# A change to a kernel

A Trainium2 kernel in raw Bass. Each change is traced through the code before it is run; then its result is given, and at the end why.

## The inputs

From the reference program:

~~~python
D_MODEL = 1024
BATCH = 1
SEQ = 256
DEPTH = 2
CHUNK = 64
N_MIXERS = 2
RMS_EPS = 1e-6
SWA_WINDOW = 128
SWA_CHUNKS = SWA_WINDOW // CHUNK
A_HEADS = 16
A_KV_HEADS = 4
A_GROUP = A_HEADS // A_KV_HEADS
A_HEAD_DIM = 64
A_Q_DIM = A_HEADS * A_HEAD_DIM
A_KV_DIM = A_KV_HEADS * A_HEAD_DIM
A_QKV_DIM = A_Q_DIM + 2 * A_KV_DIM
B_QK_HEADS = 8
B_V_HEADS = 16
B_HEAD_DIM = 128
B_QK_DIM = B_QK_HEADS * B_HEAD_DIM
B_V_DIM = B_V_HEADS * B_HEAD_DIM
B_CONV_DIM = 2 * B_QK_DIM + B_V_DIM
B_IN_DIM = B_CONV_DIM + B_V_DIM + 2 * B_V_HEADS
CONV_WIDTH = 4
D_FF_DENSE = 2816
N_EXPERTS = 8
TOP_K = 2
D_FF_EXPERT = 3584
kernel_name = 'hybrid_swa_sink_gdn_moe_trunk'
_drawn_inputs = setup_inputs
def setup_inputs(seed: int = 0) -> dict:
    key = jax.random.key(seed)
    ks = jax.random.split(key, 24)
    n_a = (DEPTH + 1) // 2
    n_b = DEPTH // 2
    f32 = jnp.float32
    def w(k, shape, fan_in):
        return jax.random.normal(k, shape, f32) * (fan_in ** -0.5)
    dt = jnp.exp(jax.random.uniform(ks[9], (n_b, B_V_HEADS), f32, np.log(1e-3), np.log(1e-1)))
    return {
        'x': jax.random.normal(ks[0], (BATCH, SEQ, D_MODEL), f32),
        'norm_g': 1.0 + 0.02 * jax.random.normal(ks[1], (DEPTH, 2, D_MODEL), f32),
        'final_norm_g': 1.0 + 0.02 * jax.random.normal(ks[2], (D_MODEL,), f32),
        'attn_w_qkv': w(ks[3], (n_a, D_MODEL, A_QKV_DIM), D_MODEL),
        'attn_b_qkv': 0.02 * jax.random.normal(ks[4], (n_a, A_QKV_DIM), f32),
        'attn_sinks': 0.5 * jax.random.normal(ks[5], (n_a, A_HEADS), f32),
        'attn_w_o': w(ks[6], (n_a, A_Q_DIM, D_MODEL), A_Q_DIM),
        'dn_w_in': w(ks[7], (n_b, D_MODEL, B_IN_DIM), D_MODEL),
        'dn_conv_w': w(ks[8], (n_b, CONV_WIDTH, B_CONV_DIM), CONV_WIDTH),
        'dn_a_log': jnp.log(jax.random.uniform(ks[10], (n_b, B_V_HEADS), f32, 1.0, 16.0)),
        'dn_dt_bias': dt + jnp.log(-jnp.expm1(-dt)),
        'dn_norm_g': 1.0 + 0.02 * jax.random.normal(ks[11], (n_b, B_HEAD_DIM), f32),
        'dn_w_o': w(ks[12], (n_b, B_V_DIM, D_MODEL), B_V_DIM),
        'ffn_w_gate': w(ks[13], (n_a, D_MODEL, D_FF_DENSE), D_MODEL),
        'ffn_w_up': w(ks[14], (n_a, D_MODEL, D_FF_DENSE), D_MODEL),
        'ffn_w_down': w(ks[15], (n_a, D_FF_DENSE, D_MODEL), D_FF_DENSE),
        'moe_w_router': w(ks[16], (n_b, D_MODEL, N_EXPERTS), D_MODEL),
        'moe_w_gate': w(ks[17], (n_b, N_EXPERTS, D_MODEL, D_FF_EXPERT), D_MODEL),
        'moe_w_up': w(ks[18], (n_b, N_EXPERTS, D_MODEL, D_FF_EXPERT), D_MODEL),
        'moe_w_down': w(ks[19], (n_b, N_EXPERTS, D_FF_EXPERT, D_MODEL), D_FF_EXPERT),
    }
def setup_inputs(seed=0):
    import zlib
    import numpy as np
    out = dict(_drawn_inputs(seed))
    spreads = {}
    factors = {}
    for name, (base, spread) in spreads.items():
        noise = np.random.default_rng([zlib.crc32(name.encode()), seed]).standard_normal(out[name].shape)
        drawn = base * np.exp(spread * noise) if base else spread * noise
        out[name] = jnp.asarray(drawn.astype(out[name].dtype))
    for name, factor in factors.items():
        out[name] = (out[name] * factor).astype(out[name].dtype)
    return out
~~~

## The kernel

This version passes the check below. Parts that the changes do not touch are left out, as marked.

~~~python
from contextlib import ExitStack
import numpy as np
import concourse.bass as bass
from concourse import mybir
ALU = mybir.AluOpType
ACT = mybir.ActivationFunctionType
F32 = mybir.dt.float32
F32R = mybir.dt.float32r
I32 = mybir.dt.int32
U32 = mybir.dt.uint32
AX_X = mybir.AxisListType.X
P = 128
SEQ = 256
TB = SEQ // P
# ... lines 15 to 23 left out
QK_DIM, V_DIM, BH = 1024, 2048, 128
# ... lines 25 to 29 left out
NE = 8
FFE = 3584
ECH = 4
TILE, TILES = 32, 3
SLOTS = TILE * TILES
PASSES = -(-SEQ // SLOTS)
TURNS = PASSES * NE
BIG = 1e30
PANEL = 2048
# ... lines 39 to 41 left out
def table():
# ... lines 43 to 52 left out
    parts["iota32"] = j % TILE + 0 * i
    parts["dump"] = np.where(j < TILES, 4 * (2 * SEQ + TILE * j + i % TILE), 0) + i // TILE
# ... lines 55 to 60 left out
def alibi():
    slope = np.exp2(-8.0 * np.arange(1, HEADS + 1, dtype=np.float32) / HEADS)
    dist = np.abs(np.arange(CHUNK)[:, None] + CHUNK - np.arange(2 * CHUNK)[None, :]).astype(np.float32)
    a = -(slope.reshape(PAIRS, 2, 1, 1) * dist).transpose(1, 2, 0, 3).reshape(P, PAIRS, 2 * CHUNK)
    first = a.copy()
    first[:, :, :CHUNK] = -BIG
    return np.ascontiguousarray(np.stack([first, a]).astype(np.float32).reshape(2, P, PAIRS * P))
def trunk(nc, x, norm_g, final_norm_g, w_qkv, b_qkv, sinks, w_o, w_in, conv_w, a_log, dt_bias, dn_norm_g,
          dn_w_o, f_gate, f_up, f_down, w_router, e_gate, e_up, e_down, tab, ali, out):
    sems = {}
# ... lines 71 to 76 stand in the diff
        return nc.alloc_sbuf_tensor_at(name, [parts, n], dt, offset=base + int(kb * KB))
    raw = at("raw", RAW * PANEL, 0)
    whi = at("whi", SPLIT * PANEL, 48, F32R)
    wlo = at("wlo", SPLIT * PANEL, 72, F32R)
    ring = [at(f"ring{n}", PANEL, kb) for n, kb in enumerate((96, 104, 24, 32, 40, 0, 8, 16, 48, 72, 56, 80, 64, 88))]
    xhi = at("xhi", 2048, 96, F32R)
    xlo = at("xlo", 2048, 104, F32R)
    X = at("X", TB * D, 112)[:, :].rearrange("p (b d) -> p b d", b=TB)
    tabs = at("tabs", 10 * P, 120)
    par = at("par", 964, 128)
    S = at("S", GH * BH, 131.875)[:, :].rearrange("p (h d) -> p h d", h=GH)
# ... lines 88 to 129 left out
    sel32 = at("sel32", TB * P, W0 + 21)[:, :].rearrange("p (b s) -> p b s", b=TB)
    picked = at("picked", D, W0 + 16)
    rowcol = at("rowcol", 4, W0 + 30.125)
    next_rows = at("next_rows", 2 * TILES, W0 + 30.25, I32)
    gather_rows = next_rows[:, TILES:2 * TILES]
    scatter_rows = at("scatter_rows", TILES, W0 + 30.3125, I32)
    dest = at("dest", TB * TURNS, W0 + 30.5)[:, :].rearrange("p (b e) -> p b e", b=TB)
    tilerow = at("tilerow", TB * TURNS * 2 * TILES, W0 + 30.75)[:, :].rearrange("p (b e t) -> p b e t", b=TB, t=2 * TILES)
    over1, over2, pos32 = (at(n_, TB * (TURNS + 1), W0 + kb)[:, :].rearrange("p (b e) -> p b e", b=TB)
                           for n_, kb in (("over1", 32), ("over2", 32.25), ("pos32", 32.5)))
# ... lines 140 to 142 left out
    xg = xg_rows[:, :].rearrange("p (t k s) -> p t k s", t=TILES, k=KT)
    ylast = at("ylast", TILES * 256, W0 + 26)
    yrow = at("yrow", TILES * 256, W0 + 33)
    zeros = at("zeros", D, W0 + 0)
    chosen = at("chosen", 2 * TB * D, W0 + 0)[:, :].rearrange("p (k b d) -> p k b d", k=2, b=TB)
    esil = at("esil", TILES * 512, W0 + 36)[:, :].rearrange("p (t c) -> p t c", t=TILES)
    ehid = at("ehid", TILES * 256, W0 + 57)
    ehT = [at(f"ehT{n}", TILES * 256, W0 + 60 + 3 * n) for n in range(2)]
    selr = at("selr", TB * TILES * P, W0 + 54)[:, :].rearrange("p (b t s) -> p b t s", b=TB, t=TILES)
    selTr = at("selTr", TB * TILES * P, W0 + 66)
    late = at("late", 2 * P, W0 + 70)
    iota32, dump = late[:, 0:P], late[:, P:P + 2 * TILES]
# ... lines 155 to 176 left out
    pos = small(TB * (TURNS + 1)).rearrange("p (b e) -> p b e", b=TB)
# ... lines 178 to 183 left out
    own, earlier = ranks[:, 0:3 * NE], ranks[:, 3 * NE:6 * NE]
# ... lines 185 to 192 left out
    with ExitStack() as ctx:
        def sem(name):
            if name not in sems:
                sems[name] = ctx.enter_context(nc.semaphore(name))
            return sems[name]
# ... lines 198 to 203 left out
        def wide(w, n0):
            for half in range(2):
                panels.append((w[half * 512:half * 512 + 512, n0:n0 + 512].rearrange("(k p) n -> p k n", p=P), 4))
        def narrow(w, n0):
            panels.append((w[:, n0:n0 + 256].rearrange("(k p) n -> p k n", p=P), 8))
# ... lines 209 to 211 left out
        for n0 in QKV_COLS:
            wide(w_qkv, n0)
# ... lines 214 to 226 left out
        def project_panel(g, m):
# ... lines 228 to 230 left out
            else:
                n0, half = 2 * QK_DIM + m // 4 * V_DIM + g * 512, m % 2
                panels.append((w_in[half * 512:half * 512 + 512, n0:n0 + 512].rearrange("(k p) n -> p k n", p=P), 4))
# ... lines 234 to 248 left out
        P_MOE = len(panels)
        EP = FFE // 256 * 3
        assert EP % RING == 0 and P_MOE % RAW == 3 and P_MOE % SPLIT == 0
        HEAD = 8
        B_MOE = P_MOE + HEAD
        AHEAD_OF_LOOP = RING - HEAD
        dense_landed = [16 * len(range(n, P_MOE, RAW)) for n in range(RAW)] + list(LANDED_ONCE)
        def expert_slot(n):
            return ring[(n - P_MOE) % RING]
        def expert_landed(n, done):
            r = n - P_MOE
            return landed[r % RING], done * (16 * EP // RING) + (dense_landed[r % RING] + 16 * (r // RING + 1))
# ... lines 261 to 264 left out
        class Split:
            def __init__(self, one):
                self.one, self.n = one, 0
            def upto(self, n):
                while self.n <= min(n, P_MOE - 1):
                    self.one(self.n, self.n)
                    self.n += 1
        def last_turn(engine):
            again = engine.value_load(npass[0:1, 0:1], min_val=0, max_val=PASSES - 1)
            return again * NE + (NE - 1)
        FILLED = ((2, 3, 4, 5, 6, 7, 7, 8, 9, 10, 11, 12, 12, 12), (2, 3, 4, 5, 6, 8, 9, 10, 11, 12, 13, 14, 15, 16),
                  (2, 3, 4, 5, 6, 8, 9, 10, 11, 12, 13, 14, 15, 16), (0, 0, 1, 2, 3, 4, 4, 4, 4, 4, 4, 4, 4, 4))
        AHEAD = ((4, 5, 6, 6, 7, 7, 8, 8, 9, 9), (4, 5, 6, 7, 8, 8, 9, 9, 10, 11), (4, 5, 6, 7, 8, 8, 9, 9, 10, 11),
                 (3, 3, 4, 4, 4, 4, 4, 4, 4, 4))
        LAST_BANKS = (6, 7, 0, 1, 2, 3, 4, 5)
        def of_blocks(t, lv, odd):
            if odd is None:
                return t.rearrange("p n (g c) -> p n g c", c=1 << lv)
            return t.rearrange("p n (g two c) -> p n g two c", two=2, c=1 << lv)[:, :, :, odd, :]
        def conv_src(t):
            return bank[(4, 5, 2, 3)[t // 2]][:, t % 2 * SEQ:(t % 2 + 1) * SEQ]
        def tap(g, t, w):
            tile = (2 * g + t) if t < 2 else (8 + 2 * g + t - 2) if t < 4 else (16 + 4 * g + t - 4)
            return convw_v[:, w, tile:tile + 1]
        def group_part(g):
            return oall[g % 2]
# ... lines 291 to 299 left out
        def _(sp):
# ... lines 301 to 306 left out
            def panel(n, src, free):
                if free is not None:
                    sp.wait_ge(lo_ready, free)
                k = src.shape[1]
                if n == 0:
                    sp.dma_start(raw[:, 0:PANEL // 2].rearrange("p (k n) -> p k n", k=2), src[:, 0:2, :])\
                        .then_inc(first_half_landed, 16)
                    sp.dma_start(raw[:, PANEL // 2:PANEL].rearrange("p (k n) -> p k n", k=2), src[:, 2:4, :])\
                        .then_inc(landed[0], 16)
                    return
                sp.dma_start(slot(raw, n, RAW).rearrange("p (k n) -> p k n", k=k), src).then_inc(landed[n % RAW], 16)
            def upto(n0, n1):
                for n in range(n0, n1):
# ... lines 320 to 331 left out
            sp.wait_ge(sem("x_ready"), 2)
# ... lines 333 to 335 left out
            upto(P_FFN + 3, P_MOE)
# ... lines 337 to 339 left out
            def expert_panel(n, src):
                sp.dma_start(expert_slot(n)[:, :].rearrange("p (k n) -> p k n", k=src.shape[1]), src)\
                    .then_inc(landed[(n - P_MOE) % RING], 16)
            def in_rows(w, e, c, i):
                n, width = (4, 512) if c == ECH - 1 else (2, 1024)
                s_ = w[bass.ds(e, 1), :, c * 1024:c * 1024 + width].rearrange("a (p k) n -> p (a k) n", k=KT)
                return s_[:, n * i:n * i + n, :]
            down_rows = e_down.rearrange("e r n -> (e r) n")
            def head():
                for i in range(RING):
                    if i < 2:
                        sp.wait_ge(panel_used, PROJ[GROUPS - 1, 5] + 1)
                    elif i < 8:
                        sp.wait_ge(lo_ready, P_MOE - 6 + i - 2 + 1)
                    else:
                        sp.wait_ge(panel_used, P_MOE - 3 + (i - 8) // 2 + 1)
                    expert_panel(P_MOE + i, in_rows((e_gate, e_up)[i % 2], 0, i // 8, i % 8 // 2))
            def body(e, it, following):
                def panel_of(i, src):
                    sp.wait_ge(panel_used, it * EP + (B_MOE + i - RING + 1))
                    expert_panel(B_MOE + i, src)
                def gate_up(c, e_, at_, first, end):
                    for j in range(first, end):
                        panel_of(at_ + j, in_rows((e_gate, e_up)[j % 2], e_, c, j // 2))
                def down(c, at_):
                    n = 4 if c == ECH - 1 else 8
                    s_ = down_rows[bass.ds(e * FFE + c * 1024, n * P), :].rearrange("(p k) n -> p k n", k=n)
                    for i in range(n // 2):
                        panel_of(at_ + i, s_[:, 2 * i:2 * i + 2, :])
                gate_up(1, e, G1, AHEAD_OF_LOOP, 8)
                down(0, D0)
                gate_up(2, e, G2, 0, 8)
                down(1, D1)
                gate_up(3, e, G3, 0, 4)
                down(2, D2)
                if following is not None:
                    gate_up(0, following, GN, 0, 8)
                    down(3, D3)
                    gate_up(1, following, EP + G1, 0, AHEAD_OF_LOOP)
                else:
                    down(3, D3_LAST)
# ... lines 381 to 383 left out
            with sp.Fori(0, final) as it:
                e, following = sp.snap(it % NE), sp.snap((it + 1) % NE)
                body(e, it, following)
            body(NE - 1, final, None)
# ... lines 388 to 394 left out
        def _(pool):
            pool.memset(halfneg, -0.5).then_inc(sem("pool_const"), 1)
            pool.wait_ge(sem("pool_const"), 1)
            def rsqrt(dst, src, n, asked, count, scale):
                pool.wait_ge(sem(asked), count)
                pool.tensor_scalar(src, src, scale, EPS, ALU.mult, ALU.add).then_inc(sem("mean_ready"), 1)
                powers[0] += 1
                pool.wait_ge(sem("mean_ready"), powers[0])
                pool.tensor_tensor(dst, src, halfneg[:, 0:n], ALU.pow).then_inc(sem("rs_ready"), 1)
# ... lines 404 to 418 left out
            pool.wait_ge(sem("x_ready"), 2)
# ... lines 420 to 427 left out
            def scaled(g, src0, dst, fac):
                for b in range(TB):
# ... lines 430 to 432 left out
                    d_ = dst[:, 4 * b:4 * b + 4, :].rearrange("p (k r) f -> p k r f", r=2)
# ... lines 434 to 471 left out
            def body(it, last):
                pool.wait_ge(sem("yrow_ready"), it + 1)
                pool.wait_ge(sem("scatter_rows_ready"), it + 1)
                pool.wait_ge(sem("pool_const"), it * 2 + 2)
                pool.tensor_tensor(rowcol[:, 3:4], halfneg[:, 0:1], halfneg[:, 1:2], ALU.mult).then_inc(sem("pool_const"), 1)
                for t in range(TILES):
                    pool.indirect_dma_start(y_rows.rearrange("r (q c) -> (r q) c", q=4),
                                            bass.IndirectOffsetOnAxis(ap=scatter_rows[:, t:t + 1].bitcast(U32), axis=0),
                                            yrow[:, t * 256:(t + 1) * 256], None).then_inc(sem("y_stored"), 16)
                if not last:
                    pool.wait_ge(sem("numbers_read"), it + 2)
                    pool.wait_ge(sem("pool_const"), it * 2 + 3)
                    pool.tensor_tensor(rowcol[:, 3:4], halfneg[:, 0:1], halfneg[:, 1:2], ALU.mult).then_inc(sem("pool_const"), 1)
                    for t in range(TILES):
                        pool.indirect_dma_start(picked[:, t * 256:(t + 1) * 256], None, h2_rows.rearrange("r (q c) -> (r q) c", q=4),
                                                bass.IndirectOffsetOnAxis(ap=gather_rows[:, t:t + 1].bitcast(U32), axis=0))\
                            .then_inc(sem("rows_gathered"), 16)
            pool.wait_ge(sem("npass_ready"), 1)
            final = last_turn(pool)
            with pool.Fori(0, final) as it:
                body(it, False)
            body(final, True)
# ... lines 494 to 499 left out
        def _(act):
# ... lines 501 to 505 left out
            def hi(n, v):
# ... lines 507 to 509 left out
                if v == 0:
                    act.copy(whi[:, PANEL // 2:PANEL], raw[:, PANEL // 2:PANEL]).then_inc(hi_ready, 1)
                    return
                act.copy(slot(whi, n, SPLIT), slot(raw, n, RAW)).then_inc(hi_ready, 1)
# ... lines 514 to 530 left out
            act.copy(whi[:, 0:PANEL // 2], raw[:, 0:PANEL // 2]).then_inc(sem("first_half_hi"), 1)
# ... lines 532 to 537 left out
            act.copy(vsh[HD:P, 0, :], qkv[0:HD, 0, QKV - 256:])
            act.copy(vsh[0:HD, 1, :], qkv[HD:P, 0, QKV - 256:])
            act.copy(vsh[HD:P, 1, :], qkv[0:HD, 1, QKV - 256:]).then_inc(sem("vsh_ready"), 1)
            hi_panels.upto(4)
            def heads_sb(f0, f1, step):
                for f in range(f0, f1, step):
                    act.wait_ge(sem("head_psum"), f + 1)
                    act.copy(head_dst(f), head_src(f)).then_inc(sem("head_sb"), 1)
# ... lines 546 to 558 left out
            def probs_T(n):
# ... lines 560 to 562 left out
                for h in range(2):
                    i = act.copy(pT[:, 4 * h:4 * h + 4, :], bank[h].rearrange("p (j c) -> p j c", j=4))
                i.then_inc(sem("pT_ready"), 1)
            def attended_hi(n):
                act.wait_ge(sem("oT_psum"), n + 1)
                o_ = bank[2 + n % 2].rearrange("p (j t) -> p j t", j=PAIRS)
                act.copy(xhi[:, :].rearrange("p (j t) -> p j t", j=PAIRS)[:, :, n * CHUNK:(n + 1) * CHUNK], o_)\
# ... lines 570 to 587 left out
            for c in range(FCH + 1):
                if c < FCH:
# ... lines 590 to 592 left out
                    for b in range(TB):
                        i = act.activation(sil[:, b * 256:b * 256 + 256], bank[b][:, 0:256], ACT.Silu, scale=rs[:, b:b + 1])
# ... lines 595 to 597 left out
                    act.copy(hhi[:, :], bank[2]).then_inc(sem("hhi_ready"), 1)
# ... lines 599 to 601 left out
            act.copy(hhi[:, 0:256], wba[:, :]).then_inc(sem("wba_hi"), 1)
# ... lines 603 to 605 left out
            act.copy(hid[0:2 * VH, 0:SEQ], bank[4][0:2 * VH, 0:SEQ]).then_inc(sem("baT_ready"), 1)
# ... lines 607 to 616 left out
            def gate_sums():
                act.wait_ge(sem("gates_psum"), 3)
                act.activation(egc, bank[5][:, 0:32], ACT.Exp)
                act.copy(gc, bank[5][:, 0:32]).then_inc(sem("gate_act"), 1)
# ... lines 621 to 629 left out
            def outputs_hi(g):
                for f in range(2):
                    act.wait_ge(sem("on_psum"), 2 * g + f + 1)
                    act.copy(onhi[:, f * 512:(f + 1) * 512], bank[f]).then_inc(sem("onhi_ready"), 1)
# ... lines 634 to 640 left out
            for g in range(GROUPS):
# ... lines 642 to 649 left out
                act.activation(group_part(g), group_part(g), ACT.Silu).then_inc(sem("z_ready"), 1)
# ... lines 651 to 655 left out
                act.activation(cvall[:, 0:4, :], cvall[:, 0:4, :], ACT.Silu).then_inc(sem("convs_ready"), 1)
# ... lines 657 to 661 left out
                for b in range(TB):
                    i = act.copy(qk[:, 4 * b:4 * b + 4, :], four(4 + b))
                i.then_inc(sem("qk_ready"), 1)
                act.wait_ge(sem("conv_ready"), 2 * g + 2)
                act.activation(cvall[:, 4:8, :], cvall[:, 4:8, :], ACT.Silu).then_inc(sem("convs_ready"), 1)
# ... lines 667 to 672 left out
                for b in range(TB):
                    i = act.copy(qkT[:, 4 * b:4 * b + 4, :], four(b))
                i.then_inc(sem("qkT_ready"), 1)
                act.wait_ge(sem("qdT_psum"), g + 1)
                for b in range(TB):
                    i = act.copy(qdecT[:, 4 * b:4 * b + 4, :], four(4 + b))
                i.then_inc(sem("qdT_ready"), 1)
                ahead(2)
                for lv in range(1, LEVELS):
                    u = g * (LEVELS - 1) + lv - 1
                    if lv < LEVELS - 1:
                        for q in range(2):
                            act.wait_ge(*((sem("TT_ready"), 4 * (u - 1) + 2 * q + 2) if lv > 1 else (sem("TT0_ready"), 2 * g + 2)))
                            for b in range(TB):
                                n_ = slice(4 * b + 2 * q, 4 * b + 2 * q + 2)
                                i = act.copy(of_blocks(Ec[:, n_, :], lv, None), of_blocks(TT[:, n_, :], lv, 0))
                            i.then_inc(sem("Ec_ready"), 1)
                    for q in range(2):
                        act.wait_ge(sem("T_psum"), 2 * u + q + 1)
                        act.copy(Tc[:, 2 * q:2 * q + 2, :], bank[q][:, 0:256].rearrange("p (h f) -> p h f", h=2))\
# ... lines 693 to 697 left out
                for b in range(TB):
                    i = act.copy(wT[:, 4 * b:4 * b + 4, :], four(4 + b))
                i.then_inc(sem("wT_ready"), 1)
                for b in range(TB):
                    act.wait_ge(sem("v_psum"), g * TB + b + 1)
                    act.copy(vnew, bank[2].rearrange("p (h d) -> p h d", h=GH)).then_inc(sem("v_ready"), 1)
# ... lines 704 to 707 left out
                    i.then_inc(sem("sq_ready"), 1)
                    if b == 0:
                        ahead(9)
            outputs_hi(GROUPS - 1)
            hi_panels.upto(P_MOE - 1)
            for j in range(4):
                act.wait_ge(sem("hT_psum"), 13 + j)
                act.copy(hTf[:, 2 * j:2 * j + 2, :], bank[j].rearrange("p (k t) -> p k t", k=2)).then_inc(sem("hTf_ready"), 1)
# ... lines 716 to 725 stand in the diff
                    act.copy(picked[:, h * 512:(h + 1) * 512], bank[6 + h]).then_inc(sem("picked_ready"), 1)
            def gathered_sb():
                for h in range(2):
                    act.wait_ge(sem("gath_psum"), h + 1)
                    rows_ = bank[6 + h].rearrange("p (k s) -> p k s", k=4)[:, :, 0:SLOTS]
                    act.copy(xg[:, :, 4 * h:4 * h + 4, :].rearrange("p t k i -> p k t i"),
# ... lines 732 to 743 stand in the diff
                    act.copy(selTr[:, 0:512], bank[6])
                    act.copy(selTr[:, 512:768], bank[7][:, 0:256]).then_inc(sem("selT_ready"), 1)
                silu(used(G2 + 8), True)
                silu(used(G3 + 4), False)
                if last:
                    return
                silu(used(GN + 8), True)
            act.wait_ge(sem("route_dve"), 1)
# ... lines 752 to 758 stand in the diff
                body(it, False)
            body(final, True)
            output_row(final * EP + (P_MOE + EP), ylast, "ylast_ready")
            act.wait_ge(sem("last_added"), 4)
            act.activation(squares[:, 0, :], X[:, 0, :], ACT.Square, accum_out=ms[:, 0:1]).then_inc(sem("last_square_ready"), 1)
        @block.vector
        def _(dve):
            chain = [0]
# ... lines 767 to 770 left out
            def lo(n, v):
                if v == 0:
                    h_ = slice(0, PANEL // 2)
                    dve.wait_ge(sem("first_half_hi"), 1)
                    dve.tensor_tensor(wlo[:, h_], raw[:, h_], whi[:, h_].bitcast(F32), ALU.subtract)\
                        .then_inc(sem("first_half_lo"), 1)
                    h_ = slice(PANEL // 2, PANEL)
                    dve.wait_ge(hi_ready, 1)
                    dve.tensor_tensor(wlo[:, h_], raw[:, h_], whi[:, h_].bitcast(F32), ALU.subtract).then_inc(lo_ready, 1)
# ... lines 780 to 793 left out
            def add_y(used, nth):
                for h in range(2):
                    dve.wait_ge(*((panel_used, used) if h else (sem("half_rows"), nth)))
# ... lines 797 to 799 left out
                    i.then_inc(sem("x_ready"), 1)
# ... lines 801 to 935 left out
            def add_outputs(g, h, first_bank):
                dve.wait_ge(panel_used, WO[g, h] + 1)
                for b in range(TB):
                    s_ = X[:, b, h * 512:(h + 1) * 512]
                    i = dve.tensor_tensor(s_, s_, bank[first_bank(b, h)], ALU.add)
# ... lines 941 to 1045 left out
                    dve.wait_ge(sem("zg_ready"), g + 1)
                    dve.tensor_tensor(z_, z_, otmp[b][:, :], ALU.mult).then_inc(sem("o_done"), 1)
                    if b == 0:
                        ahead(9)
            outputs_lo(GROUPS - 1)
            lo_panels.upto(P_MOE - 1)
            for h in range(2):
                add_outputs(GROUPS - 1, h, lambda b, h: 4 + 2 * b + h).then_inc(sem("x_ready"), 1)
            dve.wait_ge(sem("x_ready"), 6)
# ... lines 1055 to 1063 stand in the diff
                dve.scalar_tensor_tensor(out=H3[:, b, :], in0=X[:, b, :], scalar=rs[:, b:b + 1], in1=gain3[:, :],
                                         op0=ALU.mult, op1=ALU.mult).then_inc(sem("h2_ready"), 1)
# ... lines 1066 to 1072 stand in the diff
                dve.wait_ge(sem("esil_ready"), u + 1)
                if earlier_:
# ... lines 1075 to 1081 stand in the diff
            def select(turn):
                for b in range(TB):
                    i = dve.tensor_scalar(sel[:, b, :], tb_("iota"), pos[:, b, bass.ds(turn, 1)], None, ALU.is_equal)
                return i
            def select32(turn):
                for b in range(TB):
                    i = dve.tensor_scalar(sel32[:, b, :], iota32, pos32[:, b, bass.ds(turn, 1)], None, ALU.is_equal)
                return i
            def select_last(turn):
                for b in range(TB):
                    for t in range(TILES):
                        i = dve.tensor_scalar(selr[:, b, t, :], iota32, float(TILE * t), pos[:, b, bass.ds(turn, 1)],
# ... lines 1094 to 1102 left out
            def body(it, last):
                if last:
                    select_last(it)
                hidden(it * ECH + 1, False, True)
                if not last:
                    dve.wait_ge(sem("numbers_read"), it + 1)
                    select32(it + 1).then_inc(sem("sel_ready"), 1)
                hidden(it * ECH + 2, True, True)
                if not last:
# ... lines 1112 to 1118 stand in the diff
                    for t in range(TILES):
                        i = dve.transpose(xg[:, t, :, :], picked[:, t * 256:(t + 1) * 256].rearrange("p (j k) -> p k j", k=KT))
                    i.then_inc(sem("xg_ready"), 2)
                if last:
# ... lines 1123 to 1131 stand in the diff
            for b in range(TB):
                i = dve.tensor_copy(lg[:, b * NE:(b + 1) * NE], bank[6 + b][:, 0:NE])
            link(i)
            topu = topi.bitcast(U32)
            for b in range(TB):
                i = dve.max(top[:, b * NE:(b + 1) * NE], lg[:, b * NE:(b + 1) * NE])
            link(i)
            for b in range(TB):
                i = dve.max_index(topu[:, b * NE:(b + 1) * NE], top[:, b * NE:(b + 1) * NE], lg[:, b * NE:(b + 1) * NE])
# ... lines 1141 to 1164 left out
            dve.tensor_scalar(pos[:, :, TURNS:], pos[:, :, 0:1], -float(PASSES * SLOTS), None, ALU.add)
# ... lines 1166 to 1171 left out
            dve.tensor_scalar(over1, pos, TILE - 0.5, 1.0, ALU.is_gt, ALU.mult)
            link(dve.tensor_scalar(over2, pos, 2 * TILE - 0.5, 1.0, ALU.is_gt, ALU.mult))
            link(dve.scalar_tensor_tensor(out=pos32, in0=over1, scalar=-float(TILE), in1=pos, op0=ALU.mult, op1=ALU.add))
            link(dve.scalar_tensor_tensor(out=pos32, in0=over2, scalar=-float(TILE), in1=pos32, op0=ALU.mult, op1=ALU.add))
# ... lines 1176 to 1186 left out
            link(dve.scalar_tensor_tensor(out=dest, in0=dest, scalar=-2.0 * SEQ, in1=pos[:, :, 0:TURNS],
                                          op0=ALU.add, op1=ALU.subtract))
            lists = ((0, dest), (TILES, rowcol[:, 0:TB].unsqueeze(2).broadcast_to([P, TB, TURNS])))
            for t, rows_ in lists:
                dve.tensor_tensor(tilerow[:, :, :, t + 1], rows_, over1[:, :, 0:TURNS], ALU.mult)
                i = dve.tensor_tensor(tilerow[:, :, :, t + 2], rows_, over2[:, :, 0:TURNS], ALU.mult)
            link(i)
            for t, rows_ in lists:
                i = dve.tensor_tensor(tilerow[:, :, :, t], rows_, tilerow[:, :, :, t + 1], ALU.subtract)
            link(i)
            for t, rows_ in lists:
                i = dve.tensor_tensor(tilerow[:, :, :, t + 1], tilerow[:, :, :, t + 1], tilerow[:, :, :, t + 2], ALU.subtract)
            link(i)
            link(dve.tensor_copy(scatter_rows[:, :], dump[:, 0:TILES]))
# ... lines 1201 to 1203 left out
            link(dve.reciprocal(gt[:, 0:2], gt[:, 0:2]))
            link(dve.tensor_tensor(gt[:, 2:4], gt[:, 0:2], e2[:, 0:2], ALU.mult))
            for b in range(TB):
                e_ = slice(b * NE + NE - 1, b * NE + NE)
                i = dve.tensor_scalar(cmb[:, b:b + 1], oh1[:, e_], gt[:, b:b + 1], None, ALU.mult)
            link(i)
            for b in range(TB):
                e_ = slice(b * NE + NE - 1, b * NE + NE)
# ... lines 1212 to 1219 stand in the diff
                body(it, False)
            body(final, True)
            for b in range(TB):
                for q in range(4):
                    dve.wait_ge(sem("last_comb_psum"), 4 * b + q + 1)
                    s_ = X[:, b, q * 256:(q + 1) * 256]
                    dve.scalar_tensor_tensor(out=s_, in0=bank[LAST_BANKS[4 * b + q]][:, 0:256], scalar=cmb[:, b:b + 1], in1=s_,
                                             op0=ALU.mult, op1=ALU.add).then_inc(sem("last_added"), 1)
# ... lines 1228 to 1237 left out
        def _(pe):
# ... lines 1239 to 1278 left out
            def row_half(n, b, lhs, first, last):
                use(n)
                for k in range(2):
                    for h in range(2):
                        i = triple(bank[4 + 2 * b + h], *lhs(k, b), n, slice(k * 1024 + h * 512, k * 1024 + (h + 1) * 512),
                                   first and k == 0, last and k == 1)
# ... lines 1285 to 1294 left out
            def row_panel(n, lhs, first, last):
                for b in range(TB):
                    i = row_half(n, b, lhs, first, last)
                i.then_inc(panel_used, 1)
                return n + 1
            def transposed(h_, norm):
                for j in range(4):
# ... lines 1302 to 1304 left out
                        pe.wait_ge(sem("x_ready"), 2 * (norm - 1) + j // 2 + 1)
                    for kk in range(2):
                        for b in range(TB):
                            k = 2 * j + kk
                            i = pe.transpose(bank[j][:, kk * SEQ + b * P:kk * SEQ + (b + 1) * P],
                                             h_[:, b, k * P:(k + 1) * P], ident)
                    i.then_inc(sem("hT_psum"), 1)
            def keep_clock(count, o_):
                for _ in range(count):
# ... lines 1314 to 1342 left out
            def scores(n_, j0, j1):
                if n_ >= 2:
                    pe.wait_ge(sem("score_sb"), n_ - 1)
                for j in range(j0, j1):
                    o_ = bank[6 - 2 * (n_ % 2) + j // 4][:, j % 4 * P:(j % 4 + 1) * P]
                    i = pe.matmul(o_, qT[:, n_, 2 * j:2 * j + 2, :].rearrange("p h q -> p (h q)"),
                                  kT[:, j // 2, n_ * CHUNK:n_ * CHUNK + P], start=True, stop=True)
# ... lines 1350 to 1503 left out
            for g in range(GROUPS):
                done = [0]
                def filling(place):
                    for k in range(done[0], FILLED[g][place]):
# ... lines 1508 to 1515 left out
                    done[0] = max(done[0], FILLED[g][place])
                for half in range(2):
                    pe.wait_ge(sem(("prj_qk_ready", "prj_v_ready")[half]), g + 1)
                    for t in range(4 * half, 4 * half + 4):
                        src = (group_part(g), prj_v)[half]
                        for b in range(TB):
                            i = pe.transpose(conv_src(t)[:, b * P:(b + 1) * P], src[:, b, t % 4 * P:(t % 4 + 1) * P], ident)
# ... lines 1523 to 1651 left out
                    i = pe.matmul(bank[6 + b][:, 0:NE], hTf[:, k, b * P:(b + 1) * P], wr[:, k * NE:(k + 1) * NE],
                                  start=k == 0, stop=k == KT - 1)
            i.then_inc(sem("gates_psum"), 1)
            keep_clock(13, bank[1])
            pe.wait_ge(sem("masks_ready"), 1)
            pe.matmul(bank[0][:, 0:3 * NE], tb_("tri"), own, start=True, stop=False)
            pe.matmul(bank[0][:, 0:3 * NE], tb_("ones"), earlier, start=False, stop=True).then_inc(sem("gates_psum"), 1)
            keep_clock(8, bank[1])
            pe.wait_ge(sem("h2lo_ready"), TB)
# ... lines 1661 to 1667 stand in the diff
                    for n in (n0 + 2 * i, n0 + 2 * i + 1):
                        pe.wait_ge(*expert_landed(n, done))
                        w.append(expert_slot(n)[:, :].rearrange("p (k s h c) -> p k s h c", k=k_, s=2, h=2))
                    for k in range(k_):
# ... lines 1672 to 1678 stand in the diff
            def down(n0, done, u, even, m0, m1, wide_, first, last):
                pe.wait_ge(sem("ehT_ready"), u + 1)
                eT = ehT[0 if even else 1]
                for m in range(m0, m1):
                    n = n0 + m
                    pe.wait_ge(*expert_landed(n, done))
                    w = expert_slot(n)
                    for k in range(2):
                        for t in range(TILES):
# ... lines 1688 to 1701 stand in the diff
                pe.wait_ge(sem("sel_ready"), tokens + 1)
                for h in range(2):
                    s_ = slice(h * 512, (h + 1) * 512)
                    for b in range(TB):
                        pe.matmul(bank[6 + h], sel[:, b, :], h2hi[:, b, s_], start=b == 0, stop=False)
                        i = pe.matmul(bank[6 + h], sel[:, b, :], h2lo[:, b, s_], start=False, stop=b == TB - 1)
                    i.then_inc(sem("pick_psum"), 1)
            def gather():
                by_block = picked[:, :].rearrange("p (r k) -> p k r", k=KT)
                for h in range(2):
                    pe.wait_ge(sem("picked_ready"), 2)
# ... lines 1713 to 1720 stand in the diff
                if last:
                    pe.wait_ge(sem("selr_ready"), 1)
                    for t in range(TILES):
                        for b in range(TB):
                            k = t * TB + b
                            i = pe.transpose(bank[6 + k // 4][:, k % 4 * P:(k % 4 + 1) * P], selr[:, b, t, :], ident)
                    i.then_inc(sem("selT_psum"), 1)
                down(B_MOE + D0, it, it * ECH, True, 3, 4, True, False, False)
                if last:
                    pe.wait_ge(sem("selT_ready"), 1)
                hidden_done(it * ECH + 1)
                gate_up(B_MOE + G2, it, 0, 8)
# ... lines 1733 to 1739 stand in the diff
                hidden_done(it * ECH + 2)
                gate_up(B_MOE + G3, it, 0, 4, False)
                down(B_MOE + D2, it, it * ECH + 2, True, 0, 4, True, False, False)
                if not last:
                    pe.wait_ge(sem("xg_ready"), it * 2 + 4)
                hidden_done(it * ECH + 3)
# ... lines 1746 to 1766 stand in the diff
            pe.wait_ge(sem("ylast_ready"), 1)
            for b in range(TB):
                for q in range(4):
                    p_ = slice(TILE * q, TILE * (q + 1))
                    for t in range(TILES):
                        i = pe.matmul(bank[LAST_BANKS[4 * b + q]][:, 0:256], selTr[p_, (t * TB + b) * P:(t * TB + b + 1) * P],
                                      ylast[p_, t * 256:(t + 1) * 256], start=t == 0, stop=t == TILES - 1)
                    i.then_inc(sem("last_comb_psum"), 1)
# ... lines 1775 to 1796 left out
~~~

## The check

Each version is built for the chip and then run in the instruction-level simulator with its race detector on. The run must end, and the outputs must be finite and agree with the reference within bounds. A version can fail by a data race, a semaphore race, a deadlock, NaN or inf, wrong values, a read of memory that it has not written, or a refusal by the build. The simulator fills memory that was never written with NaN and refuses most reads of bytes that still belong to an earlier tile. The race detector takes semaphore waits and drains, with what follows from them, as order. Queue order serves between TensorE's matmuls and transposes, except in the row-tile case below; on another engine it does not order a compute instruction's write after an earlier compute instruction's read, whatever the distance. It also counts as data races, when nothing orders them, two engines on one PSUM bank and 32-partition quadrant, reads included; two matmuls from different row tiles of one tiling mode into one bank and quadrant; and two Pool instructions in which different Q7 cores both read or both write the same 16 partitions, the cores being counted from each operand's start partition. A wait on an engine's compute instruction covers its earlier compute instructions. Most reads of SBUF or PSUM bytes last written under another tensor's name are refused, padding included.

## Change 1, to the kernel above

~~~diff
--- before.py
+++ after.py
@@ -71,6 +71,7 @@
     psum = nc.alloc_psum_tensor("banks", [P, 8 * 512], F32)
     bank = [psum[:, n * 512:(n + 1) * 512] for n in range(8)]
     products = psum[:, 0:TILES * 512].rearrange("p (t c) -> p t c", t=TILES)
+    first_products = psum[:, 5 * 512:(5 + TILES) * 512].rearrange("p (t c) -> p t c", t=TILES)
     base = (nc.sbuf_base + 63) // 64 * 64
     KB = 1024
     def at(name, n, kb, dt=F32, parts=P):
@@ -716,10 +717,10 @@
             for b in range(TB):
                 act.wait_ge(sem("h2_ready"), b + 1)
                 act.copy(h2hi[:, b, :], H3[:, b, :]).then_inc(sem("h2hi_ready"), 1)
-            def silu(used, wide_):
+            def silu(used, wide_, src=products):
                 n_ = 512 if wide_ else 256
                 act.wait_ge(panel_used, used)
-                act.activation(esil[64:P, :, 0:n_], products[0:64, :, 0:n_], ACT.Silu).then_inc(sem("esil_ready"), 1)
+                act.activation(esil[64:P, :, 0:n_], src[0:64, :, 0:n_], ACT.Silu).then_inc(sem("esil_ready"), 1)
             def picked_rows(done):
                 for h in range(2):
                     act.wait_ge(sem("pick_psum"), done + (h + 1))
@@ -732,12 +733,13 @@
                              rows_.rearrange("p k (t i) -> p k t i", t=TILES)).then_inc(sem("xg_ready"), 1)
             def output_row(used, dst, name):
                 act.wait_ge(panel_used, used)
-                act.copy(dst[:, 0:512], bank[4])
-                act.copy(dst[:, 512:768], bank[5][:, 0:256]).then_inc(sem(name), 1)
+                act.copy(dst[:, 0:512], bank[3])
+                act.copy(dst[:, 512:768], bank[4][:, 0:256]).then_inc(sem(name), 1)
             def body(it, last):
                 def used(i):
                     return it * EP + (B_MOE + i)
                 output_row(used(0), yrow, "yrow_ready")
+                act.wait_ge(sem("ehid_ready"), it * ECH + 1)
                 silu(used(G1 + 8), True)
                 if last:
                     act.wait_ge(sem("selT_psum"), 1)
@@ -752,7 +754,7 @@
             act.activation(e2[:, 0:2], e2[:, 0:2], ACT.Exp).then_inc(sem("route_act"), 1)
             picked_rows(0)
             gathered_sb()
-            silu(P_MOE + 8, True)
+            silu(P_MOE + 8, True, first_products)
             act.wait_ge(sem("npass_ready"), 1)
             final = last_turn(act)
             with act.Fori(0, final) as it:
@@ -1055,9 +1057,6 @@
             for b in range(TB):
                 i = dve.tensor_tensor_reduce(H3[:, b, :], X[:, b, :], X[:, b, :], 1.0, 0.0, ALU.mult, ALU.add, ms[:, b:b + 1])
             i.then_inc(sem("ms_ready"), 1)
-            for h in range(2):
-                i = dve.memset(bank[4 + h], 0.0)
-            i.then_inc(sem("zeroed"), 1)
             dve.wait_ge(gain_loaded, 16)
             dve.wait_ge(sem("rs_ready"), 4 + 3 * GROUPS)
             for b in range(TB):
@@ -1066,7 +1065,7 @@
             def h2_low(b):
                 dve.wait_ge(sem("h2hi_ready"), b + 1)
                 dve.tensor_tensor(h2lo[:, b, :], H3[:, b, :], h2hi[:, b, :].bitcast(F32), ALU.subtract).then_inc(sem("h2lo_ready"), 1)
-            def hidden(u, even, wide_, earlier_=True):
+            def hidden(u, even, wide_, earlier_=True, src=products):
                 k_, n_ = (8, 512) if wide_ else (4, 256)
                 by_row = lambda t, s: t[64:P, :, s * n_ // 2:(s + 1) * n_ // 2].rearrange("p t (j k) -> p t k j", k=k_)
                 eT = ehT[0 if even else 1]
@@ -1075,7 +1074,7 @@
                     dve.wait_ge(sem("ehT_ready"), u)
                 for s in range(2):
                     i = dve.tensor_tensor(ehid[64 * s:64 * s + 64, 0:TILES * n_ // 2].rearrange("p (t k j) -> p t k j", t=TILES, k=k_),
-                                          by_row(products, s), by_row(esil, s), ALU.mult)
+                                          by_row(src, s), by_row(esil, s), ALU.mult)
                 i.then_inc(sem("ehid_ready"), 1)
                 dve.wait_ge(sem("ehid_ready"), u + 1)
                 dve.transpose(eT[:, 0:TILES * n_ // 2], ehid[:, 0:TILES * n_ // 2]).then_inc(sem("ehT_ready"), 1)
@@ -1112,7 +1111,7 @@
                     dve.wait_ge(sem("y_stored"), it * 48 + 112)
                     dve.tensor_copy(scatter_rows[:, :], next_rows[:, 0:TILES]).then_inc(sem("scatter_rows_ready"), 1)
                     dve.wait_ge(sem("scatter_rows_ready"), it + 2)
-                    next_turn_rows(it + 1, it + 2).then_inc(sem("numbers_read"), 1)
+                    next_turn_rows(it + 1, it + 2, bank[6]).then_inc(sem("numbers_read"), 1)
                 hidden(it * ECH + 3, False, False)
                 if not last:
                     dve.wait_ge(sem("rows_gathered"), it * 16 * TILES + 16 * TILES + 16)
@@ -1123,9 +1122,9 @@
                     add_chosen()
                     return
                 hidden(it * ECH + 4, True, True)
-            def next_turn_rows(turn, count):
+            def next_turn_rows(turn, count, numbers):
                 dve.wait_ge(sem("numbers_psum"), count)
-                e_ = bank[6][:, 0:TURNS * 2 * TILES].rearrange("p (e t) -> p e t", t=2 * TILES)[:, bass.ds(turn, 1), :]
+                e_ = numbers[:, 0:TURNS * 2 * TILES].rearrange("p (e t) -> p e t", t=2 * TILES)[:, bass.ds(turn, 1), :]
                 return dve.scalar_tensor_tensor(out=next_rows[:, :].unsqueeze(1), in0=e_, scalar=4.0, in1=dump.unsqueeze(1),
                                                 op0=ALU.mult, op1=ALU.add)
             dve.wait_ge(sem("gates_psum"), 4)
@@ -1212,8 +1211,8 @@
                 i = dve.scalar_tensor_tensor(out=cmb[:, b:b + 1], in0=oh2[:, e_], scalar=gt[:, 2 + b:3 + b], in1=cmb[:, b:b + 1],
                                              op0=ALU.mult, op1=ALU.add)
             link(i)
-            next_turn_rows(0, 1).then_inc(sem("numbers_read"), 1)
-            hidden(0, True, True, False)
+            next_turn_rows(0, 1, bank[0]).then_inc(sem("numbers_read"), 1)
+            hidden(0, True, True, False, first_products)
             dve.wait_ge(sem("npass_ready"), 1)
             final = last_turn(dve)
             with dve.Fori(0, final) as it:
@@ -1661,7 +1660,7 @@
             def token_tile(first, t, q, width):
                 at_ = t * width
                 return bank[first + at_ // 512][TILE * q:TILE * (q + 1), at_ % 512:at_ % 512 + width]
-            def gate_up(n0, done, first, end, wide_=True):
+            def gate_up(n0, done, first, end, wide_=True, first_bank=0):
                 k_, n_ = (2, 512) if wide_ else (4, 256)
                 for i in range(first // 2, end // 2):
                     w = []
@@ -1672,7 +1671,7 @@
                         kt = k_ * i + k
                         for t in range(TILES):
                             for q in range(4):
-                                last = pe.matmul(bank[t][TILE * q:TILE * (q + 1), 0:n_].rearrange("p (s c) -> p s c", s=2),
+                                last = pe.matmul(bank[first_bank + t][TILE * q:TILE * (q + 1), 0:n_].rearrange("p (s c) -> p s c", s=2),
                                                  xg[:, t, kt, :], w[q // 2][:, k, :, q % 2, :],
                                                  start=kt == 0, stop=kt == KT - 1)
                     last.then_inc(panel_used, 2)
@@ -1688,14 +1687,14 @@
                             h_ = (t * (8 if wide_ else 4) + 2 * m + k) * TILE
                             for q in range(4):
                                 at_ = k * 1024 + q * 256
-                                i = pe.matmul(token_tile(4, t, q, 256), eT[:, h_:h_ + TILE], w[:, at_:at_ + 256],
+                                i = pe.matmul(token_tile(3, t, q, 256), eT[:, h_:h_ + TILE], w[:, at_:at_ + 256],
                                               start=first and m == 0 and k == 0 and t % 2 == 0, stop=last and m == m1 - 1 and k == 1, skip_group_check=t % 2 == 1)
                     i.then_inc(panel_used, 1)
             def hidden_done(u):
                 pe.wait_ge(sem("ehid_ready"), u + 1)
-            def row_numbers():
-                for b in range(TB):
-                    i = pe.matmul(bank[6][:, 0:TURNS * 2 * TILES], sel32[:, b, :], tilerow[:, b, :, :].rearrange("p e t -> p (e t)"),
+            def row_numbers(numbers):
+                for b in range(TB):
+                    i = pe.matmul(numbers[:, 0:TURNS * 2 * TILES], sel32[:, b, :], tilerow[:, b, :, :].rearrange("p e t -> p (e t)"),
                                   start=b == 0, stop=b == TB - 1)
                 i.then_inc(sem("numbers_psum"), 1)
             def pick(tokens):
@@ -1713,8 +1712,9 @@
                     for k in range(4):
                         i = pe.transpose(bank[6 + h][:, k * P:(k + 1) * P], by_block[:, 4 * h + k], ident)
                     i.then_inc(sem("gath_psum"), 1)
-            def body(it, last):
-                hidden_done(it * ECH)
+            def body(it, last, first=False):
+                if not first:
+                    hidden_done(it * ECH)
                 gate_up(B_MOE + G1, it, 0, 8)
                 pe.wait_ge(sem("yrow_ready"), it + 1)
                 down(B_MOE + D0, it, it * ECH, True, 0, 3, True, True, False)
@@ -1733,7 +1733,7 @@
                 pe.wait_ge(sem("ehT_ready"), it * ECH + 2)
                 if not last:
                     pe.wait_ge(sem("sel_ready"), it + 2)
-                    row_numbers()
+                    row_numbers(bank[6])
                 down(B_MOE + D1, it, it * ECH + 1, False, 0, 4, True, False, False)
                 if not last:
                     pe.wait_ge(sem("numbers_read"), it + 2)
@@ -1746,21 +1746,20 @@
                 if not last:
                     gate_up(B_MOE + GN, it, 0, 8)
                 down(B_MOE + (D3_LAST if last else D3), it, it * ECH + 3, False, 0, 2, False, False, True)
-            pe.wait_ge(sem("zeroed"), 1)
             pick(0)
             keep_clock(4, bank[1])
             gather()
             keep_clock(6, bank[1])
             pe.wait_ge(sem("xg_ready"), 2)
-            gate_up(P_MOE, 0, 0, 4)
+            gate_up(P_MOE, 0, 0, 4, True, 5)
             pe.wait_ge(sem("scatter_rows_ready"), 1)
-            row_numbers()
-            gate_up(P_MOE, 0, 4, 8)
+            row_numbers(bank[0])
+            gate_up(P_MOE, 0, 4, 8, True, 5)
             pe.wait_ge(sem("numbers_read"), 1)
             pe.wait_ge(sem("npass_ready"), 1)
             final = last_turn(pe)
             for it in range(NE - 2):
-                body(it, False)
+                body(it, False, it == 0)
             with pe.Fori(NE - 2, final) as it:
                 body(it, False)
             body(final, True)
~~~

### Trace

1. The diff, hunk by hunk.
   - Adds `first_products`, columns 2560 to 4095 of `psum`: banks 5, 6, 7.
   - `silu` takes a source, by default `products` (banks 0 to 2).
   - `output_row` reads banks 3 and 4 instead of 4 and 5. The ACT `body` adds a wait on `ehid_ready >= it*ECH+1`.
   - ACT's first `silu` reads `first_products`.
   - The DVE memset of banks 4 and 5, with `zeroed`, goes.
   - `hidden` takes a source.
   - `next_turn_rows` takes its bank: 6 in the body, 0 for the first call. The first `hidden` reads `first_products`.
   - `gate_up` takes `first_bank`.
   - `down` writes from bank 3. `row_numbers` takes its bank.
   - PE's `body` skips `hidden_done(0)` on the first turn.
   - PE's prologue drops the `zeroed` wait, puts the first products at bank 5 and the first numbers in bank 0.

2. Shapes. 5 + TILES = 8, so the view ends at 8*512, the end of `psum`. `bank[first_bank + t]` gives 5, 6, 7, and `token_tile(3, t, q, 256)` gives bank 3 columns 0 and 256, then bank 4 column 0. `output_row` copies 512 and 256 columns from the same places. Numbers take 3*8*6 = 144 columns if PASSES is 3 (ceil(256/96)), inside one bank. ACT and DVE may read PSUM, and the operands keep their partitions. No shape fault.

3. Are banks 6 and 7 free when the first `gate_up` starts? `pick(0)` and `gather()` fill them; ACT copies them to `picked` and `xg`. The two `gathered_sb` copies each add 1 to `xg_ready`, and PE waits for 2 before the first product. Bank 5 was last read by DVE's `add_outputs`. PE waits `h2lo_ready >= TB`, which DVE raises later on its own stream, and a wait covers its earlier instructions. Closed for all three.

4. The removed `zeroed` wait stood before `pick(0)`, and also stood for DVE's reads of banks 4 to 7. The `h2lo_ready` wait covers the output additions. The router logits in banks 6 and 7 are read before DVE's later chain makes `sel`, and `pick` waits `sel_ready >= 1`. The masks wait, `masks_ready`, also lies after the logits in the data. No write of PE lost its order here.

5. Bank 0 for the first numbers. Its earlier content is the rank sums, `bank[0][:, 0:3*NE]`, read by DVE to form `pos`. PE waits `scatter_rows_ready >= 1`; the copy into `scatter_rows` follows `pos`, `over1` and `tilerow` through `link`. The exact increment is among the left-out lines, but printed data dependence puts the rank read first. ACT's `hTf` copy from bank 0 precedes the router matmuls. PE then writes numbers in bank 0 while banks 5 to 7 hold half-finished groups: the Trainium skill's PSUM page has `first_mm` clear bits only in its own bank and quadrants, so those sums survive.

6. Bank 0 next becomes a G1 product. DVE reads it in `next_turn_rows(0, 1, bank[0]).then_inc(sem("numbers_read"), 1)`, and PE has `pe.wait_ge(sem("numbers_read"), 1)` before any `body`. Closed. Bank 1 held only clock-keeping matmuls of PE, and bank 2 an `hTf` source already consumed.

7. Turn 0 without `hidden_done(0)`. PE writes G1 into banks 0 to 2 while ACT reads 5 to 7 at partitions 0 to 63, and DVE reads them at 64 to 127. Disjoint banks from PE; disjoint quadrants between ACT and DVE. `xg` is only read. Does anything reuse 5 to 7 too early? `down` of D0 waits `ehT_ready >= 1`, raised after DVE's products for u = 0, which themselves waited `esil_ready >= 1`. Every later `pick`, number or transpose in bank 6 or 7 follows on PE. Ordered.

8. `esil` lost a guard: formerly PE's wait kept G1 from finishing before DVE had read `esil`. Could ACT overwrite it at turn 0? ACT now waits `ehid_ready >= 0*4+1 = 1`, the increment of `hidden(0)`, whose multiplies read `esil`. At it = 1 it is 5, from `hidden(4)`, and at a middle turn, 5, it is 21, from `hidden(20)`. At the final turn it is final*4+1, from the previous body's last call. Overwriting cannot occur.

9. Can that added wait close a cycle? `hidden(0)` needs `esil_ready >= 1`, from ACT's earlier prologue, and `panel_used = P_MOE+8` needs only loaded panels and `numbers_psum`. DVE's `numbers_psum >= 1` is given halfway. ACT's `output_row` precedes the new wait, so PE's `yrow_ready >= 1` does not hang on it. DVE goes on to `hidden(1)`, which needs ACT, whose added wait needs only the finished `hidden(0)`. No cycle; one engine raises `ehid_ready`.

10. `output_row` at it = 0 waits `panel_used >= B_MOE = P_MOE+8` and reads banks 3 and 4 before any `down`. The removed memset had made banks 4 and 5 zero. What is there now? Bank 3 holds the j = 3 transposes, kk and b covering columns 0 to 511 on all partitions; bank 4 holds the last output projection, b = 0, h = 0, 512 columns. Both are written, finite, and in the same `banks` tensor.

11. Where does that stale `yrow` go? Pool scatters it by `scatter_rows`, which is `dump[:, 0:TILES]` at turn 0: quarter rows 4*(512+32t+i%32)+i//32, that is rows 512 to 607. Token rows are below 2*SEQ = 512, as `dest` with its -2.0*SEQ offset on top of `dump` implies. Rows of the dump area therefore hold nonzero numbers. Would a choice of the last expert gather one expecting zero? The combining lines are left out, but a `zeros` tile exists and row numbers for real choices lie under 512. Nothing printed reads the dump area.

12. Order on banks 3 and 4. ACT's first read follows DVE's `add_outputs` on bank 4 through PE's `h2lo_ready` wait and `panel_used`; bank 3 was read by ACT itself. PE's `down` waits `yrow_ready >= it+1`. Middle turn: `output_row(used(0))` waits for all of D3 and the next panels, as the counts are unchanged.

13. Accumulation without the memset. At m = 0, k = 0, t = 0 has start True in each quadrant of bank 3, clearing the whole bank's bits there. t = 1 has start False, finds clear bits in columns 256 to 511, and overwrites. t = 2 starts bank 4. `first=True` recurs at D0 each turn, so stale bits never add. Correct.

14. End. The comb uses `LAST_BANKS` 6, 7, 0 to 5. PE waits `ylast_ready`, which covers ACT's reads of 3 and 4; DVE's reads of 0 to 2 precede the last `ehT_ready`. In turns with `row_numbers(bank[6])`, DVE reads bank 6 as before. The four row tiles q write four different banks per b.

15. Weighing: no fault is found. The riskiest new access is the turn-0 G1 product and `silu` over `esil` with `hidden_done(0)` gone, closed by `act.wait_ge(sem("ehid_ready"), it * ECH + 1)`. Some doubt remains over the stale rows in the dump area. The forecast is a pass.

Verdict before the run: it passes the check (chance of passing: 88 in 100).

### Result

The version passed the check. It also gave the right result on a Trainium2 chip.

## Why change 1 passed

A near version failed with a data race:

~~~text
PsumBankConflict: PSUM bank conflict (core 0): PE WRITE(banks) and the earlier DVE WRITE(banks) both use PSUM bank 3, partitions 0-31, and nothing orders them: the earlier instruction is DVE instruction #573 and engine PE is only synchronized with DVE instructions through #568.
Prior Instruction I-3064 : DVE Memset out=[dt.float32@banks_set+1536:[[4096, 128], [1, 512]]] mode=Const constant=0 
[cut]
~~~

From that version to this one:

~~~diff
--- before.py
+++ after.py
@@ -278,5 +278,5 @@
         AHEAD = ((4, 5, 6, 6, 7, 7, 8, 8, 9, 9), (4, 5, 6, 7, 8, 8, 9, 9, 10, 11), (4, 5, 6, 7, 8, 8, 9, 9, 10, 11),
                  (3, 3, 4, 4, 4, 4, 4, 4, 4, 4))
-        LAST_BANKS = (6, 7, 5, 0, 1, 2, 3, 4)
+        LAST_BANKS = (6, 7, 0, 1, 2, 3, 4, 5)
         def of_blocks(t, lv, odd):
             if odd is None:
@@ -1058,7 +1058,4 @@
                 i = dve.tensor_tensor_reduce(H3[:, b, :], X[:, b, :], X[:, b, :], 1.0, 0.0, ALU.mult, ALU.add, ms[:, b:b + 1])
             i.then_inc(sem("ms_ready"), 1)
-            for h in range(2):
-                i = dve.memset(bank[3 + h], 0.0)
-            i.then_inc(sem("zeroed"), 1)
             dve.wait_ge(gain_loaded, 16)
             dve.wait_ge(sem("rs_ready"), 4 + 3 * GROUPS)
@@ -1750,5 +1747,4 @@
                     gate_up(B_MOE + GN, it, 0, 8)
                 down(B_MOE + (D3_LAST if last else D3), it, it * ECH + 3, False, 0, 2, False, False, True)
-            pe.wait_ge(sem("zeroed"), 1)
             pick(0)
             keep_clock(4, bank[1])
~~~

The delicate place is bank 3, which now takes `down` output. PE's `transposed` also writes `bank[j]` for j = 3, and ACT copies it to `hTf`, while DVE is in its norm work.

The near version had DVE do `dve.memset(bank[3 + h], 0.0)` there. Its `pe.wait_ge(sem("zeroed"), 1)` stood only before `pick(0)`, after the transposes. The message names DVE's memset and a PE write in bank 3, partitions 0-31, with PE synchronized only through DVE #568, before memset #573. The PE instruction is not printed; likely it is a j = 3 transpose. The rule, from the check and the message, is that two engines on one bank and quadrant need an order.

This version has neither the memset nor the wait. The before-kernel's memset touched banks 4 and 5, outside the transposes' banks 0 to 3.

Without zeroing, ACT's first `output_row` reads finite transposes and projections. The resulting `yrow` goes to dump rows 512 to 607. `pe.wait_ge(sem("yrow_ready"), it + 1)` then holds `down` back from banks 3 and 4. Its first matmul in each bank and quadrant has start True, which by the Trainium skill's PSUM page clears the written-bits there, so the old values are not added.

The trace in hindsight. The forecast was right. Steps 10, 12 and 13 decided it: finite old contents, the `yrow_ready` order, and starts that clear the bits.

Step 6 is false in "Bank 1 held only clock-keeping matmuls": the j = 1 transposes were also written there, and ACT's `hTf` copy consumed them.

Step 9 is false in "needs only loaded panels and numbers_psum". PE itself raises `numbers_psum`; to reach P_MOE + 8 it also needs `xg_ready` of 2 and `scatter_rows_ready` of 1. No cycle follows from that.

Steps 5 and 11 leaned on left-out lines, for the first `scatter_rows_ready` increment and for the combining reads. The pass settles the doubt over stale dump rows for these inputs. The trace did not see that zeroing bank 3 would itself race.

To carry over. When a change moves an accumulator to other PSUM banks, check any memset that moves with it against the other engines' accesses to the new bank, reads included, and if it is dropped, check what the first read finds and whether the first matmul in each bank and quadrant has start set.
